# A change to a kernel

A Trainium2 kernel in raw Bass. Each change is traced through the code before it is run; then its result is given, and at the end why.

## The inputs

From the reference program:

~~~python
D_MODEL = 2048
BATCH = 1
SEQ = 256
DEPTH = 1
GRID_W = 64
CTX_LEN = 256
EPS = 1e-6
F32 = jnp.float32
SSD_D_INNER = 2048
SSD_HEADDIM = 64
SSD_HEADS = SSD_D_INNER // SSD_HEADDIM
SSD_GROUPS = 4
SSD_STATE = 128
SSD_CHUNK = 128
SSD_CONV = 5
SSD_GN = SSD_GROUPS * SSD_STATE
SSD_XBC = SSD_D_INNER + 2 * SSD_GN
HY_WIDTH = 2048
HY_ORDER = 2
HY_SHORT = 3
HY_EMB = 33
HY_BANDS = (HY_EMB - 1) // 2
HY_FILTER_HIDDEN = 64
HY_DECAY_TARGET = 1e-2
HY_FAST_DECAY_PCT = 0.3
HY_SLOW_DECAY_PCT = 1.5
N_BRANCH = 2
COL_Z = 0
COL_XBC = COL_Z + SSD_D_INNER
COL_DT = COL_XBC + SSD_XBC
COL_HY = COL_DT + 2 * SSD_HEADS
COL_GATE = COL_HY + (HY_ORDER + 1) * HY_WIDTH
IN_COLS = COL_GATE + N_BRANCH * D_MODEL
MOE_GROUPS = 4
MOE_PER_GROUP = 4
MOE_EXPERTS = MOE_GROUPS * MOE_PER_GROUP
MOE_HIDDEN = 512
MOE_TOPK = 2
kernel_name = 'hybrid_ssd_hyena_hmoe_dit_block'
~~~

The reference program's inputs, by name, type and shape:

~~~text
x: float32 [1, 256, 2048]
c: float32 [1, 2048]
ctx: float32 [1, 256, 2048]
c_ctx: float32 [2048]
ada_w: float32 [1, 2048, 12288]
ada_b: float32 [1, 12288]
norm1_g: float32 [1, 2048]
w_in: float32 [1, 2048, 15424]
ssd_conv_w: float32 [1, 5, 3072]
ssd_conv_b: float32 [1, 3072]
ssd_dt_bias: float32 [1, 2, 32]
ssd_a_log: float32 [1, 2, 32]
ssd_d: float32 [1, 32]
ssd_norm_g: float32 [1, 2048]
w_ssd_out: float32 [1, 2048, 2048]
hy_conv_w: float32 [1, 3, 6144]
hy_conv_b: float32 [1, 6144]
hy_f_w1: float32 [1, 33, 64]
hy_f_b1: float32 [1, 64]
hy_f_freq1: float32 [1, 64]
hy_f_w2: float32 [1, 64, 64]
hy_f_b2: float32 [1, 64]
hy_f_freq2: float32 [1, 64]
hy_f_w3: float32 [1, 64, 8192]
hy_bias: float32 [1, 2, 2048]
w_hy_out: float32 [1, 2048, 2048]
gate_b: float32 [1, 4096]
w_o: float32 [1, 2048, 2048]
norm2_g: float32 [1, 2048]
moe_w_rg: float32 [1, 2048, 4]
moe_b_rg: float32 [1, 4]
moe_w_re: float32 [1, 2048, 16]
moe_b_re: float32 [1, 16]
moe_w_gate: float32 [1, 16, 2048, 512]
moe_w_up: float32 [1, 16, 2048, 512]
moe_w_down: float32 [1, 16, 512, 2048]
final_g: float32 [2048]
~~~

## The kernel

This version passes the check below. Parts that the changes do not touch are left out, as marked.

~~~python
import math
from contextlib import ExitStack
import numpy as np
import concourse.bass as bass
from concourse import mybir
F32 = mybir.dt.float32
F32R = mybir.dt.float32r
ACT = mybir.ActivationFunctionType
ALU = mybir.AluOpType
AX_X = mybir.AxisListType.X
ds = bass.ds
P = 128
D = 2048
L = 256
KT = D // P
TT = L // P
# ... lines 17 to 30 left out
EXPERTS, PER, HID = 16, 4, 512
MG = EXPERTS // PER
SUB = 1024
RAW, HL = 8, 4
# ... lines 35 to 83 left out
        self.sem, self.base, self.i, self.per, self.local = sem, 0, None, 0, 0
# ... lines 85 to 94 left out
        self.base, self.local, self.i, self.per = self.base + self.local - start * per, 0, i, per
    def leave(self, end):
        assert self.local == self.per, (self.local, self.per)
        self.base, self.local, self.i = self.base + end * self.per, 0, None
# ... lines 99 to 102 left out
class Stream:
    def __init__(self, k, sem):
        self.k, self.done = k, 0
        self.full = [sem(f"raw_full{s}") for s in range(RAW)]
        self.w_used, self.hi_ready, self.lo_ready = sem("w_used"), sem("hi_ready"), sem("lo_ready")
        self.base = 0
    def slot(self, j, a):
        return self.k.raw[:, j % RAW, :].rearrange("p (a n) -> p a n", a=a)
    def hi(self, j, a):
        return self.k.w_hi[:, j % HL, :].rearrange("p (a n) -> p a n", a=a)
    def lo(self, j, a):
# ... lines 114 to 119 left out
        base = self.base if used is self.lo_ready else 0
# ... lines 121 to 139 left out
    def split_lo(self, dve, i, per, j):
        dve.wait_ge(self.hi_ready, i * per + (j + 1 + self.base))
        dve.tensor_tensor(self.k.w_lo[:, j % HL, :], self.k.raw[:, j % RAW, :],
                          self.k.w_hi[:, j % HL, :].bitcast(F32), ALU.subtract).then_inc(self.lo_ready, 1)
# ... lines 144 to 147 left out
def build(nc, io, consts):
    ctx = ExitStack()
    with ctx:
# ... lines 151 to 169 left out
        k.own = Steps(sem("dve_own"))
        k.psum = [ctx.enter_context(nc.psum_tensor(f"bank{b}", [P, 512], F32)) for b in range(8)]
        k.raw = place("raw", [P, RAW, SUB])
# ... lines 173 to 180 left out
        k.ident, k.upper, k.lower, k.below, k.above, k.ones = (k.tri[:, n, :] for n in range(6))
# ... lines 182 to 184 left out
        k.small = place("small", [P, 64])
        k.hmid = place("hmid", [P, L])
        free = addr[0]
        st = Stream(k, sem)
# ... lines 189 to 221 left out
        full = place("p1_full", [P, 4, 512], at=k.where["p1_toks"][0])
        xt = place("p1_xt", [P, 2, KT, L], at=k.where["h_lo"][0])
# ... lines 224 to 263 left out
        with nc.Block() as block:
# ... lines 265 to 305 left out
            def _(pe):
# ... lines 307 to 335 left out
                def tokens(kt):
                    if kt >= 4:
                        pe.wait_ge(s.xt, kt - 3)
                    for t in range(4):
                        tr = pe.transpose(k.psum[kt % 4][:, t * P:(t + 1) * P],
                                          toks[:, t, kt * P:(kt + 1) * P], k.ident)
                    tr.then_inc(s.tokT, 1)
                def project(kt):
                    m, kk = kt // 2, kt % 2
# ... lines 345 to 592 left out
        with nc.Block() as block:
# ... lines 594 to 633 left out
            def _(pe):
# ... lines 635 to 682 left out
                def turn(i, p):
                    pe.wait_ge(s.silud, i * 4 + 2 * p + 4)
                    pe.wait_ge(s.tok_copied, i * 4 + 2 * p + 2)
                    for c in range(2):
                        for t in range(4):
                            tr = pe.transpose(k.psum[4 + 2 * p + c][:, t * P:(t + 1) * P],
# ... lines 689 to 719 left out
            def _(act):
# ... lines 721 to 759 left out
                def split(i, j):
                    beside_full(act, i, 2 * j)
                    act.wait_ge(st.w_used, i * 8 + (j + 1 + st.base))
                    act.activation(k.w_hi[:, j % HL, :], k.raw[:, 2 * j % RAW, :], ACT.Copy).then_inc(st.hi_ready, 1)
                def row(i):
# ... lines 765 to 767 left out
                    act.activation(grow[0:32, :], k.psum[4][0:32, :], ACT.Copy).then_inc(s.grow, 1)
# ... lines 769 to 783 left out
                act.wait_ge(st.w_used, 8 + HL)
# ... lines 785 to 804 left out
            def _(dve):
# ... lines 806 to 828 left out
                def tokens(i, p):
                    for c in range(2):
                        dve.wait_ge(s.turned, i * 4 + 2 * p + c + 5)
# ... lines 832 to 873 left out
                def split(i, j):
                    dve.wait_ge(st.hi_ready, i * 8 + (j + 1 + st.base))
                    dve.tensor_tensor(k.w_lo[:, j % HL, :], k.raw[:, 2 * j % RAW, :],
                                      k.w_hi[:, j % HL, :].bitcast(F32), ALU.subtract).then_inc(st.lo_ready, 1)
# ... lines 878 to 948 left out
        with nc.Block() as block:
# ... lines 950 to 1044 left out
            def _(act):
                act.sem_inc(s.ada_row, 1)
                def vector_row(v):
                    act.wait_ge(s.ada_used, 32 * v + 32)
                    act.wait_ge(s.ada_made, 2 * v + 2)
                    act.activation(arow[:], k.psum[0][:], ACT.Copy).then_inc(s.ada_row, 1)
                for g in range(GROUPS):
                    act.wait_ge(s.ydone, g + 1)
                    act.activation(bgt[:], k.xbc_act[:, ds(g, 1), 0:L].rearrange("p a n -> p (a n)"), ACT.Copy)
                    act.activation(cgt[:], k.ct[:, ds(g, 1), :].rearrange("p a n -> p (a n)"),
                                   ACT.Copy).then_inc(s.staged, 1)
# ... lines 1056 to 1167 left out
        k.ys_hi = place("ys_hi", [P, KT, L], F32R, at=free)
        k.ys_lo = place("ys_lo", [P, KT, L], F32R, at=after("ys_hi"))
# ... lines 1170 to 1176 left out
        (z.gate, z.yz, z.sq, z.ms, z.root, z.scaled, z.turned, z.full, z.hi, z.lo, z.sig, z.kept, z.kept0) = sems(
# ... lines 1178 to 1222 left out
        (s.zeroed, s.tables, s.w3, s.decay, s.padded, s.summed, s.conved, s.folded, s.turned,
         s.tcopied, s.hgen, s.hmul, s.nabs, s.nadd, s.nsum, s.bfly, s.kmm, s.kcopy, s.umm, s.prod, s.vmm,
         s.z2, s.full, s.hi, s.merged, s.pool) = sems(
# ... lines 1226 to 1233 left out
        with nc.Block() as block:
# ... lines 1235 to 1238 left out
            def _(pool):
                pool.wait_ge(z.lo, GROUPS)
# ... lines 1241 to 1251 left out
                def fold_v(i):
                    pool.wait_ge(s.conved, 6 * i + 2)
                    if i:
                        pool.wait_ge(s.turned, 2 * i)
                    pool.tensor_tensor(fold[:, :, 0, :], v[:, :, 0:P], v[:, :, 255:127:-1], ALU.add)
                    pool.tensor_tensor(fold[:, :, 1, :], v[:, :, 0:P], v[:, :, 255:127:-1],
                                       ALU.subtract).then_inc(s.folded, 1)
                def fold_z(i):
                    pool.wait_ge(s.z2, i + 1)
                    pool.wait_ge(s.turned, 2 * i + 1)
                    pool.tensor_tensor(fold[:, :, 0, :], x1[:, :, 0:P], x1[:, :, 255:127:-1], ALU.add)
                    pool.tensor_tensor(fold[:, :, 1, :], x1[:, :, 0:P], x1[:, :, 255:127:-1],
                                       ALU.subtract).then_inc(s.folded, 1)
# ... lines 1265 to 1287 left out
            def _(pe):
                def z_round(i):
                    if i >= 2:
                        pe.wait_ge(z.gate, i - 1)
                    for j in range(8):
# ... lines 1293 to 1300 left out
                        mm.then_inc(st.w_used, 1)
                def z_turn(i):
                    pe.wait_ge(z.scaled, i + 1)
                    if i:
                        pe.wait_ge(z.full, i)
                    for c in range(4):
                        for t in range(TT):
                            tr = pe.transpose(k.psum[2 + c // 2][:, (c % 2) * L + t * P:(c % 2) * L + (t + 1) * P],
                                              gz[:, t, c * P:(c + 1) * P], k.ident)
                    tr.then_inc(z.turned, 1)
                def quarter(n, q, banks, a):
# ... lines 1312 to 1319 left out
                    mm.then_inc(st.w_used, 1)
                def out_slab(n):
# ... lines 1322 to 1328 left out
                    if b < 2:
                        pe.wait_ge(z.lo, q + 1)
# ... lines 1331 to 1344 left out
                def project(b):
# ... lines 1346 to 1349 left out
                    for q in range(4):
# ... lines 1351 to 1367 left out
                        mm.then_inc(st.w_used, 1)
# ... lines 1369 to 1394 left out
                def turn(n):
                    pe.wait_ge(s.folded, n + 1)
                    if n % 2 == 0 and n:
                        pe.wait_ge(s.full, n // 2)
                    for part in range(2):
                        for c in range(4):
                            tr = pe.transpose(k.psum[4 + part][:, c * P:(c + 1) * P], fold[:, c, part, :], k.ident)
                    tr.then_inc(s.turned, 1)
# ... lines 1403 to 1439 left out
            def _(act):
                def gate(i):
                    act.wait_ge(st.w_used, 8 * i + 8 + HL + st.base)
                    if i:
                        act.wait_ge(z.turned, i)
# ... lines 1445 to 1453 left out
                def root(i):
                    act.wait_ge(z.ms, i + 1)
                    act.activation(nrm[:, 4:6], nrm[:, 2:4], ACT.Sqrt).then_inc(z.root, 1)
                def z_highs(i):
                    act.wait_ge(z.full, i + 1)
                    act.activation(k.ys_hi[:, 4 * i:4 * i + 4, :], full4[:], ACT.Copy).then_inc(z.hi, 1)
                def first_gate():
                    act.wait_ge(st.w_used, GATE0 + 4 + HL + st.base)
# ... lines 1462 to 1466 left out
                def keep(b):
                    act.wait_ge(st.w_used, OUT0 + (8 if b == 1 else 4 * b + 4) + HL + st.base)
# ... lines 1469 to 1490 left out
                def copy_out(b):
                    act.wait_ge(st.w_used, HY0 + 4 * b + 4 + HL + st.base)
# ... lines 1493 to 1512 left out
                def keep_spectrum(n):
                    for m in range(4):
                        act.wait_ge(s.kmm, 4 * n + m + 1)
                        act.activation(ktab[:, m, :], k.psum[6 + m % 2][:], ACT.Copy).then_inc(s.kcopy, 1)
                def keep_turned(n):
                    act.wait_ge(s.turned, n + 1)
# ... lines 1519 to 1523 left out
                def highs(i):
                    act.wait_ge(s.full, i + 1)
                    act.activation(k.ys_hi[:, 4 * i:4 * i + 4, :], x2[:], ACT.Copy).then_inc(s.hi, 1)
# ... lines 1527 to 1552 left out
            def _(dve):
# ... lines 1554 to 1557 left out
                def norm(i):
# ... lines 1559 to 1565 left out
                def z_lows(i):
                    dve.wait_ge(z.turned, i + 1)
                    if i:
                        dve.wait_ge(z.lo, i)
# ... lines 1570 to 1572 left out
                    ins.then_inc(z.full, 1)
                    dve.wait_ge(z.hi, i + 1)
                    dve.tensor_tensor(k.ys_lo[:, 4 * i:4 * i + 4, :], full4[:],
                                      k.ys_hi[:, 4 * i:4 * i + 4, :].bitcast(F32), ALU.subtract).then_inc(z.lo, 1)
                def first_out():
                    dve.wait_ge(z.sig, 1)
                    dve.wait_ge(st.w_used, OUT0 + 7 + HL + st.base)
# ... lines 1580 to 1601 left out
                def conv(b):
# ... lines 1603 to 1613 left out
                    if i and part == 2:
                        dve.wait_ge(s.hi, i)
# ... lines 1616 to 1650 left out
                def taps(n):
# ... lines 1652 to 1660 left out
                    dve.tensor_tensor(hs[:, 1:3, :], ktab[:, 0::2, :], ktab[:, 1::2, :], ALU.subtract).then_inc(s.bfly, 1)
# ... lines 1662 to 1694 left out
                def lows(i):
                    dve.wait_ge(s.hi, i + 1)
                    own.own(dve, dve.tensor_tensor(k.ys_lo[:, 4 * i:4 * i + 4, :], x2[:],
                                                   k.ys_hi[:, 4 * i:4 * i + 4, :].bitcast(F32), ALU.subtract))
                for i in range(5):
                    first, second = 2 * i - 2, 2 * i - 1
                    for pp in range(lanes(i)):
                        b = 6 * i + pp
                        splits(b)
                        if i and pp == 5:
                            scaled(second, x2).then_inc(s.full, 1)
# ... lines 1706 to 1730 left out
        WO0, MOE0 = 64, 96
        hh = k.where["h_hi"][0]
        mt_lo_at, gt1_at = hh, hh + 4 * KT * L
        gt1 = place("gt1", [P, D], at=hh)
# ... lines 1735 to 1738 left out
        xt8 = place("xt8", [P, KT, L], at=k.where["ys_lo"][0])
        g7 = place("p7_g", [P, 2, L], at=low)
        prod7 = place("p7_prod", [P, 2, L], at=after("p7_g"))
        tmp9 = place("p9_tmp", [P, TT, 512], at=after("p7_prod"))
        wr = place("p10_wr", [P, KT, MG + EXPERTS], at=after("p9_tmp"))
        wrs = place("p10_wrs", [P, KT, MG + EXPERTS], at=after("p10_wr"))
# ... lines 1745 to 1765 left out
        xs = place("xs", [P, 3, L], at=after("gx"))
# ... lines 1767 to 1773 left out
        cc = place("cc", [P, 3 * KT], at=after("halves8") + 32)
# ... lines 1775 to 1788 left out
        (s.gated, s.merged, s.in_b, s.in_c, s.in_g, s.hi9, s.lo9, s.read, s.xd) = sems(
# ... lines 1790 to 1847 left out
        with nc.Block() as block:
            @block.sync
            def _(sp):
# ... lines 1851 to 1862 left out
                for h in range(2):
                    for t in range(TT):
                        if t == 0:
                            sp.wait_ge(s.ready, 4 + h + 1)
                        else:
                            sp.wait_ge(s.norm, 19 + h + 1)
# ... lines 1869 to 1872 left out
            def _(pool):
                for n, src in enumerate((k.ada_rows[D:2 * D], k.ada_rows[2 * D:3 * D], io["norm2_g"][0])):
                    pool.dma_start(rows8[n * KT:(n + 1) * KT, :], src.rearrange("(r m) -> r m", m=P)).then_inc(s.in_c, 16)
                pool.dma_start(wr[:, :, 0:MG], wview(io["moe_w_rg"][0])).then_inc(s.in_c, 16)
                pool.dma_start(wr[:, :, MG:], wview(io["moe_w_re"][0])).then_inc(s.in_c, 16)
                pool.dma_start(br[:, 0:MG], io["moe_b_rg"][0].partition_broadcast(P)).then_inc(s.in_c, 16)
                pool.dma_start(br[:, MG:], io["moe_b_re"][0].partition_broadcast(P)).then_inc(s.in_c, 16)
                pool.dma_start(slots[:], consts["slots"]).then_inc(s.in_r, 16)
                pool.dma_start(k.above, consts["tri"][:, 4, :]).then_inc(s.in_r, 16)
# ... lines 1882 to 1885 left out
                pool.tensor_tensor(halves8[:], k.ident[:, 0:SM], k.ident[:, SM:P], ALU.add).then_inc(s.made, 1)
                pool.wait_ge(st.w_used, WO0 - 4 + HL + st.base)
                pool.dma_start(gt1[:], k.ada_rows[0:D].partition_broadcast(P)).then_inc(s.in_b, 16)
                pool.dma_start(k.x[:], io["x"][0].rearrange("(t p) d -> p t d", p=P)).then_inc(s.in_b, 16)
                pool.wait_ge(st.w_used, MOE0 + HL + st.base)
# ... lines 1891 to 1899 left out
            def _(pe):
                for n in range(WO0):
# ... lines 1902 to 1907 left out
                    for c in range(2):
                        for kk in range(4):
                            kt = 4 * (j % 4) + kk
                            a = ((k.h_hi[:, 0, kt, :], k.h_lo[:, 0, kt, :]) if j < 4 else
                                 (k.ys_hi[:, kt, :], k.ys_lo[:, kt, :]))
                            cols = slice(c * P, (c + 1) * P)
                            mm = mm3(pe, k.psum[2 * (j // 4) + c][:, 0:L],
                                     (st.hi(n, 4)[:, kk, cols], st.lo(n, 4)[:, kk, cols]), a, kt == 0, kt == KT - 1)
                    mm.then_inc(st.w_used, 1)
                    if n == 8:
                        pe.wait_ge(s.in_c, 112)
                        pe.transpose(k.psum[4][:, 0:3 * KT], rows8[0:3 * KT, :],
                                     k.tri[0:3 * KT, 0, 0:3 * KT]).then_inc(s.turned, 1)
                    if n == 24:
                        pe.wait_ge(s.wrs, 1)
                        for kt in range(KT):
                            mm = pe.matmul(k.psum[5][:, 0:MG + EXPERTS], k.ones, wrb[:, kt, :], start=(kt == 0),
                                           stop=(kt == KT - 1))
                        mm.then_inc(s.ones_mm, 1)
                pe.wait_ge(s.wrs, 2)
                def turn_x(i):
                    pe.wait_ge(s.xd, i + 1)
                    if i:
                        pe.wait_ge(s.xt, i)
                    for c in range(4):
                        for t in range(TT):
                            tr = pe.transpose(k.psum[c // 2][:, (c % 2) * L + t * P:(c % 2) * L + (t + 1) * P],
                                              k.x[:, t, (4 * i + c) * P:(4 * i + c + 1) * P], k.ident)
                    tr.then_inc(s.turned, 1)
                def logits(i):
                    pe.wait_ge(s.xt, i + 1)
                    for c in range(4):
                        kt = 4 * i + c
                        for t in range(TT):
                            mm = pe.matmul(k.psum[2 + t][:, 0:MG + EXPERTS], xt8[:, kt, t * P:(t + 1) * P], wrs[:, kt, :],
                                           start=(kt == 0), stop=(kt == KT - 1))
                    mm.then_inc(s.raw, 1)
                for n in range(WO0, MOE0):
                    i, j = (n - WO0) // 8, n % 8
                    if j == 0 and i >= 2:
# ... lines 1948 to 1966 stand in the diff
                    mm = pe.matmul(k.psum[4][:, t * P:(t + 1) * P], k.ones, diag[:, t, :], start=True, stop=True)
                mm.then_inc(s.ones_mm, 1)
# ... lines 1969 to 1979 stand in the diff
                    for t in range(TT):
                        mm = pe.matmul(k.psum[6 + kt % 2][:, 0:MID + SM], k.x[:, t, kt * P:(kt + 1) * P], pickr[:, t, :],
                                       start=(t == 0), stop=(t == TT - 1))
                    mm.then_inc(s.picked, 1)
                def turn_picks():
                    pe.wait_ge(s.picks, 3)
                    pe.wait_ge(s.lo, KT)
                    for q in range(LIGHT):
                        for t in range(TT):
                            c = 256 * (q % 2) + t * P
                            pe.transpose(k.psum[4 + q // 2][:, c:c + P], pick[:, t, q * P:(q + 1) * P], k.ident)
# ... lines 1991 to 1995 left out
                def acts(e, kt, t):
                    if large(e):
                        tok = slice(t * P, (t + 1) * P)
                        return k.ys_hi[:, kt, tok], k.ys_lo[:, kt, tok]
                    col = slice((e // PER - 2) * P, (e // PER - 1) * P)
# ... lines 2001 to 2004 left out
                def project(e, slab, q, bank):
                    n = slab(e, q)
                    pe.wait_ge(st.lo_ready, n + 1 + st.base)
                    for kk in range(2):
                        kt = 2 * q + kk
                        w = (st.hi(n, 2)[:, kk, :], st.lo(n, 2)[:, kk, :])
# ... lines 2011 to 2015 left out
                    mm.then_inc(st.w_used, 1)
# ... lines 2017 to 2024 left out
                def turn_hidden(e):
# ... lines 2026 to 2029 left out
                    for t in range(tiles_of(e)):
                        for ft in range(4):
                            tr = pe.transpose(k.psum[2 + t][:, ft * P:(ft + 1) * P], sg[:, t, ft * P:(ft + 1) * P], k.ident)
                    tr.then_inc(s.hidt, 1)
                def down(e, j):
# ... lines 2035 to 2062 left out
                    mm.then_inc(st.w_used, 1)
# ... lines 2064 to 2079 left out
                for kind, e, q in order:
                    if kind == GATE:
                        if e == 0:
                            pe.wait_ge(s.lo, 2 * q + 2)
# ... lines 2084 to 2114 left out
                    else:
                        if e == EXPERTS - 1 and q == 0:
# ... lines 2117 to 2121 left out
            def _(act):
                def in_highs(i):
                    act.wait_ge(s.merged, i + 1)
                    act.activation(in_hi[:, 2 * i:2 * i + 2, :], k.merged[:, 2 * i:2 * i + 2, :], ACT.Copy).then_inc(s.hi9, 1)
                for n in range(WO0):
                    st.split_hi(act, 0, 0, n)
                    i, j = n // 8, n % 8
                    if j == 7:
                        act.wait_ge(st.w_used, 8 * i + 4 + HL + st.base)
# ... lines 2131 to 2134 left out
                            ins = act.activation(g7[:, c, :], k.psum[c][:, 0:L], ACT.Sigmoid,
                                                 bias=k.vcol[:, bias:bias + 1])
                        ins.then_inc(s.gated, 1)
                    if j == 5 and i:
                        in_highs(i - 1)
# ... lines 2140 to 2145 stand in the diff
                                       accum_out=nsq[:, t, i:i + 1]).then_inc(s.norm, 1)
                def keep_xt(i):
                    act.wait_ge(s.turned, i + 2)
                    for c in range(2):
                        ins = act.activation(xt8[:, 4 * i + 2 * c:4 * i + 2 * c + 2, :].rearrange("p a n -> p (a n)"),
                                             k.psum[c][:], ACT.Copy)
                    ins.then_inc(s.xt, 1)
                for n in range(WO0, MOE0):
                    i, j = (n - WO0) // 8, n % 8
                    st.split_hi(act, 0, 0, n)
                    if i == 0 and j == 3:
                        in_highs(7)
                    if i and j == 5:
# ... lines 2159 to 2168 stand in the diff
                    act.wait_ge(s.full, kt + 1)
                    act.activation(k.ys_hi[:, kt, :], xs[:, kt % 3, :], ACT.Identity, bias=cc[:, kt:kt + 1]).then_inc(s.hi, 1)
                def picked_highs(kt):
                    act.wait_ge(s.picked, kt + 1)
                    if kt >= 2:
                        act.wait_ge(s.lt_lo, kt - 1)
                    own_gx = act.activation(gx[:, kt % 2, :], k.psum[6 + kt % 2][:, 0:MID + SM], ACT.Identity,
                                            bias=cc[:, kt:kt + 1], scale=cc[:, KT + kt:KT + kt + 1])
                    own_gx.then_inc(s.gx, 1)
                    act.wait_ge(s.gx, kt + 1)
                    act.activation(mt_hi[:, kt, :], gx[:, kt % 2, 0:MID], ACT.Copy)
                    act.activation(lt[:, kt, 0:SM], gx[:, kt % 2, MID:MID + SM], ACT.Copy).then_inc(s.lt_hi, 1)
# ... lines 2181 to 2183 left out
                def silu(e):
                    act.wait_ge(st.w_used, gate_slab(e, 7) + 1 + HL + st.base)
                    if e:
                        act.wait_ge(s.hidt, e)
                    for t in range(tiles_of(e)):
                        ins = act.activation(sg[:, t, :], k.psum[t][:], ACT.Copy if little(e) else ACT.Silu)
# ... lines 2190 to 2195 left out
                def hidden_hi(e):
                    if e:
                        act.wait_ge(st.w_used, down_slab(e - 1, 7) + 1 + HL + st.base)
                    if little(e):
                        act.wait_ge(s.hsm, e // 2 + 1)
                        act.activation(hidt_hi[:, :, 0:SM], gs[:], ACT.Copy).then_inc(s.hidt_hi, 1)
                        return
                    act.wait_ge(s.hidt, e + 1)
                    for t in range(tiles_of(e)):
                        ins = act.activation(hidt_hi[:, :, t * P:(t + 1) * P],
                                             k.psum[2 + t][:].rearrange("p (f n) -> p f n", f=4), ACT.Copy)
                    ins.then_inc(s.hidt_hi, 1)
                def light_highs(q):
                    if q:
                        act.wait_ge(s.spread, 8 * q)
                    for n in range(4):
                        cols = slice(n * 512, (n + 1) * 512)
                        if q == LIGHT - 1:
                            act.wait_ge(s.ready, n + 1)
                            act.activation(lout_hi[:, cols], lout[:, cols], ACT.Copy).then_inc(s.lhi, 1)
                        elif q:
                            act.wait_ge(st.w_used, down_slab(PER * (q + 2) - 1, 2 * n + 1) + 1 + HL + st.base)
                            act.activation(lout_hi[:, cols], k.psum[4 + n][:], ACT.Copy).then_inc(s.lhi, 1)
                        else:
                            act.wait_ge(s.summed, 4 * BOTH - 3 + n)
                            act.activation(lout_hi[:, cols], lout[:, cols], ACT.Copy).then_inc(s.lhi, 1)
# ... lines 2222 to 2261 left out
                for part, (c0, c1) in enumerate(((0, 1024), (1024, 1536), (1536, 2048))):
                    for t in range(TT):
                        act.wait_ge(s.h2, (c1 // 512 - 1) * 2 + t + 1)
                        act.activation(squares[:, t, c0:c1], k.x[:, t, c0:c1], ACT.Square,
                                       accum_out=nsq[:, t, part:part + 1]).then_inc(s.norm, 1)
                act.wait_ge(s.norm, 17)
                act.activation(rms, ms, ACT.Sqrt).then_inc(s.norm, 1)
                act.wait_ge(s.norm, 19)
                for h in range(2):
                    cols = slice(h * SUB, (h + 1) * SUB)
                    act.wait_ge(s.made, MADE + 2 * h + 2)
                    act.activation(k.x[:, 1, cols], k.macc[:, 1, cols], ACT.Copy, scale=rstd[:, 1:2]).then_inc(s.norm, 1)
            @block.vector
            def _(dve):
                own = k.own
                def do(ins):
                    own.own(dve, ins)
                R20 = MG + EXPERTS
                def router_columns():
                    dve.wait_ge(s.turned, 1)
# ... lines 2282 to 2286 left out
                    dve.tensor_tensor(wrb[:], wr[:], cc[:, 0:KT].unsqueeze(2).to_broadcast([P, KT, R20]),
                                      ALU.mult).then_inc(s.wrs, 1)
                def merge(i):
                    dve.wait_ge(s.gated, i + 1)
                    dve.wait_ge(st.w_used, 8 * i + 8 + HL + st.base)
# ... lines 2292 to 2296 left out
                def in_lows(i):
                    dve.wait_ge(s.hi9, i + 1)
                    tiles = slice(2 * i, 2 * i + 2)
                    dve.tensor_tensor(in_lo[:, tiles, :], k.merged[:, tiles, :], in_hi[:, tiles, :].bitcast(F32),
                                      ALU.subtract).then_inc(s.lo9, 1)
                for n in range(WO0):
                    st.split_lo(dve, 0, 0, n)
# ... lines 2304 to 2307 left out
                    if n == 30:
                        dve.wait_ge(s.ones_mm, 1)
                        dve.tensor_tensor(br[:], br[:], k.psum[5][:, 0:R20], ALU.add).then_inc(s.wrs, 1)
                    if n % 8 == 6 and n > 8:
                        in_lows(n // 8 - 1)
                def residual(i):
                    dve.wait_ge(st.w_used, WO0 + 8 * i + 8 + HL + st.base)
                    cols = slice(i * 512, (i + 1) * 512)
                    if i:
                        dve.wait_ge(s.xd, i)
                    for t in range(TT):
                        ins = dve.tensor_tensor(tmp9[:, t, :], k.psum[4 + 2 * (i % 2) + t][:], gt1[:, cols], ALU.mult)
                    ins.then_inc(s.read, 1)
                    dve.wait_ge(s.read, i + 1)
                    for t in range(TT):
                        ins = dve.tensor_tensor(k.x[:, t, cols], k.x[:, t, cols], tmp9[:, t, :], ALU.add)
                    ins.then_inc(s.xd, 1)
                for n in range(WO0, MOE0):
                    i, j = (n - WO0) // 8, n % 8
                    st.split_lo(dve, 0, 0, n)
                    if i == 0 and j == 2:
                        merge(7)
                    if i == 0 and j == 4:
                        in_lows(7)
                    if i and j == 3:
# ... lines 2333 to 2339 stand in the diff
                dve.sem_inc(s.norm, 1)
                dve.wait_ge(s.norm, 10)
                do(dve.reciprocal(rstd, rms))
# ... lines 2343 to 2349 stand in the diff
                                             in1=br[:, 0:MG], op0=ALU.mult, op1=ALU.add)
                    ins = dve.scalar_tensor_tensor(out=r[:, t, 64:80], in0=k.psum[2 + t][:, MG:R20],
                                                   scalar=rstd[:, t:t + 1], in1=br[:, MG:], op0=ALU.mult, op1=ALU.add)
                do(ins)
# ... lines 2354 to 2359 left out
                rank, mine, myrank, heavy, hcomb = (r[:, :, a:b] for a, b in ((40, 44), (44, 47), (48, 51), (52, 53), (84, 88)))
                def first_of(top, onehot, values):
                    do(dve.tensor_reduce(top, values, AX_X, ALU.max))
                    do(dve.tensor_tensor(onehot, values, wide(top, 4), ALU.is_equal))
# ... lines 2364 to 2374 stand in the diff
                do(dve.tensor_reduce(ctop, counts, AX_X, ALU.max))
                do(dve.tensor_tensor(eq, counts, ctop.to_broadcast([P, 4]), ALU.is_equal))
                do(dve.tensor_tensor(eq, eq, pri, ALU.mult))
# ... lines 2378 to 2383 stand in the diff
                do(dve.tensor_tensor(eq, eq, rpri, ALU.mult))
                do(dve.tensor_reduce(lcut, eq, AX_X, ALU.max))
                do(dve.tensor_tensor(sel[:, 2, :], eq, lcut.to_broadcast([P, 4]), ALU.is_equal))
                do(dve.tensor_tensor(rest, most, sel[:, 2, :], ALU.add))
# ... lines 2388 to 2391 left out
                do(dve.tensor_tensor(cut2, cut2, cut1, ALU.subtract))
                do(dve.tensor_scalar(first[:, 1:2], lcut, float(PER), -float(PER), ALU.mult, ALU.add))
                do(base_of(2, cut1))
                do(base_of(3, cut2))
# ... lines 2396 to 2406 stand in the diff
                                                r[:, t, 44 + q:45 + q], ALU.is_equal, ALU.mult)
                do(ins)
                for t in range(TT):
# ... lines 2410 to 2437 stand in the diff
                    do(dve.reciprocal(gw, total))
                    for g in range(MG):
                        dst = ing if g == 0 else picked
                        do(dve.tensor_tensor(dst, r[:, :, 64 + PER * g:64 + PER * (g + 1)], wide(r[:, :, 16 + g:17 + g], PER),
# ... lines 2442 to 2447 left out
                    do(dve.tensor_tensor(r[:, :, 60:61], v2, v1, ALU.subtract))
# ... lines 2449 to 2469 left out
                def hidden(e):
                    dve.wait_ge(st.w_used, up_slab(e, 7) + 1 + HL + st.base)
# ... lines 2472 to 2487 left out
                def hidden_lo(e):
                    dve.wait_ge(s.hidt_hi, e + 1)
                    if little(e):
                        dve.tensor_tensor(hidt_hi[:, :, SM:P], gs[:], hidt_hi[:, :, 0:SM].bitcast(F32),
                                          ALU.subtract).then_inc(s.hidt_lo, 1)
# ... lines 2493 to 2498 left out
                def add_up(e, n):
                    dve.wait_ge(st.w_used, down_slab(e, 2 * n + 1) + 1 + HL + st.base)
                    if e > 1:
                        dve.wait_ge(s.summed, 4 * e + n - 7)
                    cols = slice(n * 512, (n + 1) * 512)
# ... lines 2504 to 2516 left out
                def read_light(q):
                    for n in range(4):
                        cols = slice(n * 512, (n + 1) * 512)
                        dve.wait_ge(s.lhi, 4 * q + n + 1)
                        dve.tensor_tensor(lout_lo[:, cols], k.psum[4 + n][:] if q else lout[:, cols],
                                          lout_hi[:, cols].bitcast(F32), ALU.subtract).then_inc(s.lread, 1)
# ... lines 2523 to 2530 left out
                def gated_sum(step):
                    n, t = step // 4, step // 2 % 2
                    cols = slice(n * 512, (n + 1) * 512)
                    if step == 0:
                        dve.wait_ge(s.in_g, 16)
                        dve.wait_ge(s.added, 8 * (LIGHT - 1))
                    if step % 2 == 0:
# ... lines 2538 to 2548 stand in the diff
                        if q < 7:
                            token(2 * q + 2)
                            token(2 * q + 3)
                        if q:
# ... lines 2553 to 2609 left out
                def light_full(n):
                    cols = slice(n * 512, (n + 1) * 512)
                    dve.wait_ge(st.w_used, down_slab(EXPERTS - 1, 2 * n + 1) + 1 + HL + st.base)
                    dve.tensor_tensor(lout[:, cols], k.psum[4 + n][:], gt2[:, cols], ALU.mult).then_inc(s.ready, 1)
                def light_low(n):
# ... lines 2615 to 2617 left out
                    dve.tensor_tensor(lout_lo[:, cols], lout[:, cols], lout_hi[:, cols].bitcast(F32),
                                      ALU.subtract).then_inc(s.lread, 1)
# ... lines 2620 to 2637 left out
                dve.wait_ge(s.norm, 16)
                do(dve.tensor_reduce(ms, nsq[:, :, 0:3], AX_X, ALU.add))
                do(dve.tensor_scalar(ms, ms, 1.0 / D, EPS, ALU.mult, ALU.add))
                dve.sem_inc(s.norm, 1)
                dve.wait_ge(s.norm, 18)
                do(dve.reciprocal(rstd, rms))
                dve.sem_inc(s.norm, 1)
# ... lines 2645 to 2668 left out
~~~

## The check

Each version is built for the chip and then run in the instruction-level simulator with its race detector on. The run must end, and the outputs must be finite and agree with the reference within bounds. A version can fail by a data race, a semaphore race, a deadlock, NaN or inf, wrong values, a read of memory that it has not written, or a refusal by the build. The simulator fills memory that was never written with NaN and refuses most reads of bytes that still belong to an earlier tile.

## Change 1, to the kernel above

~~~diff
--- before.py
+++ after.py
@@ -1948,19 +1948,35 @@
                         pe.wait_ge(s.read, i - 1)
                     pe.wait_ge(st.lo_ready, n + 1 + st.base)
                     pe.wait_ge(s.lo9, j + 1)
-                    for kk in range(2):
-                        kt = 2 * j + kk
-                        for t in range(TT):
+                    by_tile = n == MOE0 - 1
+                    for a in range(2):
+                        for b in range(2):
+                            t, kk = (a, b) if by_tile else (b, a)
+                            kt = 2 * j + kk
                             tok = slice(t * P, (t + 1) * P)
                             mm = mm3(pe, k.psum[4 + 2 * (i % 2) + t][:], (in_hi[:, kt, tok], in_lo[:, kt, tok]),
                                      (st.hi(n, 2)[:, kk, :], st.lo(n, 2)[:, kk, :]), kt == 0, kt == KT - 1)
+                        if by_tile and a == 0:
+                            mm.then_inc(s.raw, 1)
                     mm.then_inc(st.w_used, 1)
                     if i and j == 3:
                         turn_x(i - 1)
                     if i and j == 5:
                         logits(i - 1)
-                turn_x(3)
-                logits(3)
+                pe.wait_ge(s.xt, 3)
+                for t in range(TT):
+                    pe.wait_ge(s.xd, 4 + t)
+                    for c in range(4):
+                        tr = pe.transpose(k.psum[c // 2][:, (c % 2) * L + t * P:(c % 2) * L + (t + 1) * P],
+                                          k.x[:, t, (12 + c) * P:(13 + c) * P], k.ident)
+                        if t and c % 2:
+                            tr.then_inc(s.turned, 1)
+                pe.wait_ge(s.xt, 5)
+                for c in range(4):
+                    for t in range(TT):
+                        mm = pe.matmul(k.psum[2 + t][:, 0:MG + EXPERTS], xt8[:, 12 + c, t * P:(t + 1) * P],
+                                       wrs[:, 12 + c, :], start=False, stop=(c == 3))
+                mm.then_inc(s.raw, 1)
                 pe.wait_ge(s.diag, 1)
                 pe.wait_ge(s.read, 4)
                 for t in range(TT):
@@ -1969,11 +1985,12 @@
                 pe.wait_ge(s.picks, 1)
                 pe.wait_ge(s.in_r, 32)
                 tot = k.psum[3]
-                pe.matmul(tot[:, 64:68], k.above, r[:, 0, 16:20], start=True, stop=True)
-                pe.matmul(tot[:, 68:72], k.ones, r[:, 0, 16:20], start=True, stop=False)
-                pe.matmul(tot[:, 68:72], k.above, r[:, 1, 16:20], start=False, stop=True)
                 pe.matmul(tot[:, 72:76], k.ones, r[:, 0, 16:20], start=True, stop=False)
                 pe.matmul(tot[:, 72:76], k.ones, r[:, 1, 16:20], start=False, stop=True).then_inc(s.raw, 1)
+                ranks = k.psum[2]
+                pe.matmul(ranks[:, 64:68], k.above, r[:, 0, 16:20], start=True, stop=True)
+                pe.matmul(ranks[:, 68:72], k.ones, r[:, 0, 16:20], start=True, stop=False)
+                pe.matmul(ranks[:, 68:72], k.above, r[:, 1, 16:20], start=False, stop=True).then_inc(s.raw, 1)
                 def gather(kt):
                     if kt >= 2:
                         pe.wait_ge(s.gx, kt - 1)
@@ -2140,6 +2157,8 @@
                 def squares_of(i):
                     act.wait_ge(s.xd, i + 1)
                     for t in range(TT):
+                        if i == 3 and t:
+                            act.wait_ge(s.xd, 5)
                         if i + t:
                             act.wait_ge(s.norm, 2 * i + t)
                         act.activation(junk8[:], k.x[:, t, i * 512:(i + 1) * 512], ACT.Square,
@@ -2159,10 +2178,13 @@
                         squares_of(i - 1)
                     if i and j == 7:
                         keep_xt(i - 1)
+                act.wait_ge(s.norm, 4)
+                act.activation(k.small[:, 30:32], k.small[:, 0:2], ACT.Sqrt)
                 squares_of(3)
+                act.wait_ge(s.turned, 6)
+                act.activation(xt8[:, 14:16, :].rearrange("p a n -> p (a n)"), k.psum[1][:], ACT.Copy).then_inc(s.xt, 1)
                 act.wait_ge(s.norm, 9)
                 act.activation(rms, ms, ACT.Sqrt).then_inc(s.norm, 1)
-                keep_xt(3)
                 act.wait_ge(s.ract, 1)
                 act.activation(r[:, :, 8:12], r[:, :, 0:4], ACT.Exp).then_inc(s.ract, 1)
                 def token_highs(kt):
@@ -2333,7 +2355,20 @@
                         if i == 1:
                             dve.wait_ge(s.in_b, 32)
                         residual(i - 1)
-                residual(3)
+                dve.wait_ge(s.xd, 3)
+                for t in range(TT):
+                    last_cols = slice(3 * 512, 4 * 512)
+                    if t == 0:
+                        dve.wait_ge(s.raw, 4)
+                        do(dve.tensor_tensor(tmp9[:, t, :], k.psum[6 + t][:], gt1[:, last_cols], ALU.mult))
+                    else:
+                        dve.wait_ge(st.w_used, MOE0 + HL + st.base)
+                        dve.tensor_tensor(tmp9[:, t, :], k.psum[6 + t][:], gt1[:, last_cols], ALU.mult).then_inc(s.read, 1)
+                        dve.wait_ge(s.read, 4)
+                    dve.tensor_tensor(k.x[:, t, last_cols], k.x[:, t, last_cols], tmp9[:, t, :],
+                                      ALU.add).then_inc(s.xd, 1)
+                dve.wait_ge(s.turned, 5)
+                dve.tensor_copy(xt8[:, 12:14, :].rearrange("p a n -> p (a n)"), k.psum[0][:]).then_inc(s.xt, 1)
                 dve.wait_ge(s.norm, 8)
                 do(dve.tensor_reduce(ms, nsq, AX_X, ALU.add))
                 do(dve.tensor_scalar(ms, ms, 1.0 / D, EPS, ALU.mult, ALU.add))
@@ -2343,7 +2378,7 @@
                 for t in range(TT):
                     ins = dve.tensor_scalar(diag[:, t, :], k.ident, rstd[:, t:t + 1], None, ALU.mult)
                 ins.then_inc(s.diag, 1)
-                dve.wait_ge(s.raw, 4)
+                dve.wait_ge(s.raw, 5)
                 dve.wait_ge(s.made, 2)
                 for t in range(TT):
                     dve.scalar_tensor_tensor(out=r[:, t, 4:8], in0=k.psum[2 + t][:, 0:MG], scalar=rstd[:, t:t + 1],
@@ -2364,11 +2399,28 @@
                     do(dve.tensor_tensor(onehot, onehot, over_tokens(pri, 4), ALU.mult))
                     do(dve.tensor_reduce(cut, onehot, AX_X, ALU.max))
                     do(dve.tensor_tensor(onehot, onehot, wide(cut, 4), ALU.is_equal))
+                def token_scaled(kt):
+                    if kt == 0:
+                        dve.wait_ge(s.ones_mm, 2)
+                    if kt >= 3:
+                        dve.wait_ge(s.hi, kt - 2)
+                        dve.wait_ge(s.lo, kt - 2)
+                    dve.scalar_tensor_tensor(out=xs[:, kt % 3, :], in0=xt8[:, kt, :], scalar=cc[:, KT + kt:KT + kt + 1],
+                                             in1=k.psum[4][:, 0:L], op0=ALU.mult, op1=ALU.mult).then_inc(s.full, 1)
+                def token_lows(kt):
+                    dve.wait_ge(s.hi, kt + 1)
+                    dve.scalar_tensor_tensor(out=k.ys_lo[:, kt, :], in0=xs[:, kt % 3, :], scalar=cc[:, kt:kt + 1],
+                                             in1=k.ys_hi[:, kt, :].bitcast(F32), op0=ALU.add,
+                                             op1=ALU.subtract).then_inc(s.lo, 1)
+                def token(kt):
+                    if kt + 1 < KT:
+                        token_scaled(kt + 1)
+                    token_lows(kt)
                 first_of(top, og, lg)
                 dve.sem_inc(s.picks, 1)
                 do(dve.tensor_tensor(r[:, :, 0:4], lg, wide(top, 4), ALU.subtract))
                 dve.sem_inc(s.ract, 1)
-                dve.wait_ge(s.raw, 5)
+                dve.wait_ge(s.raw, 6)
                 counts = k.psum[3][:, 72:76]
                 def base_of(q, c):
                     return dve.tensor_scalar(first[:, q:q + 1], c, -float(PER), float(PER * MG), ALU.mult, ALU.add)
@@ -2378,6 +2430,9 @@
                 do(dve.tensor_reduce(hcut, eq, AX_X, ALU.max))
                 do(base_of(0, hcut))
                 dve.sem_inc(s.first, 1)
+                token_scaled(0)
+                token(0)
+                token(1)
                 do(dve.tensor_tensor(most, eq, hcut.to_broadcast([P, 4]), ALU.is_equal))
                 do(dve.tensor_reduce(ctop, counts, AX_X, ALU.min))
                 do(dve.tensor_tensor(eq, counts, ctop.to_broadcast([P, 4]), ALU.is_equal))
@@ -2396,11 +2451,13 @@
                 dve.sem_inc(s.first, 1)
                 do(dve.tensor_tensor(sel[:, 0, :], rest, cut1.to_broadcast([P, 4]), ALU.is_equal))
                 do(dve.tensor_tensor(sel[:, 1, :], rest, cut2.to_broadcast([P, 4]), ALU.is_equal))
-                do(dve.tensor_copy(rank, k.psum[3][:, 64:72].rearrange("p (t n) -> p t n", t=TT)))
+                dve.wait_ge(s.raw, 7)
+                do(dve.tensor_copy(rank, k.psum[2][:, 64:72].rearrange("p (t n) -> p t n", t=TT)))
                 for dst, of in ((mine, og), (myrank, rank)):
                     do(dve.tensor_tensor(of_sel[:], of.unsqueeze(2).to_broadcast([P, TT, LIGHT, MG]),
                                          sel.unsqueeze(1).to_broadcast([P, TT, LIGHT, MG]), ALU.mult))
                     do(dve.tensor_reduce(dst, of_sel[:], AX_X, ALU.add))
+                st.split_lo(dve, 0, 0, MOE0)
                 for t in range(TT):
                     for a, n, q in ((0, P, 0), (P, P, 1), (MID, SM, 2), (MID + SM, SM, 2)):
                         ins = dve.tensor_scalar(pick[:, t, a:a + n], slots[:, 0:n], r[:, t, 48 + q:49 + q],
@@ -2410,28 +2467,11 @@
                     ins = dve.tensor_scalar(pickr[:, t, :], pick[:, t, 0:MID + SM], rstd[:, t:t + 1], None, ALU.mult)
                 do(ins)
                 dve.sem_inc(s.picks, 1)
-                def token_scaled(kt):
-                    if kt == 0:
-                        dve.wait_ge(s.ones_mm, 2)
-                    if kt >= 3:
-                        dve.wait_ge(s.hi, kt - 2)
-                        dve.wait_ge(s.lo, kt - 2)
-                    dve.scalar_tensor_tensor(out=xs[:, kt % 3, :], in0=xt8[:, kt, :], scalar=cc[:, KT + kt:KT + kt + 1],
-                                             in1=k.psum[4][:, 0:L], op0=ALU.mult, op1=ALU.mult).then_inc(s.full, 1)
-                def token_lows(kt):
-                    dve.wait_ge(s.hi, kt + 1)
-                    dve.scalar_tensor_tensor(out=k.ys_lo[:, kt, :], in0=xs[:, kt % 3, :], scalar=cc[:, kt:kt + 1],
-                                             in1=k.ys_hi[:, kt, :].bitcast(F32), op0=ALU.add,
-                                             op1=ALU.subtract).then_inc(s.lo, 1)
                 def picked_lows(kt):
                     dve.wait_ge(s.lt_hi, kt + 1)
                     dve.tensor_tensor(mt_lo[:, kt, :], gx[:, kt % 2, 0:MID], mt_hi[:, kt, :].bitcast(F32), ALU.subtract)
                     dve.tensor_tensor(lt[:, kt, SM:P], gx[:, kt % 2, MID:MID + SM], lt[:, kt, 0:SM].bitcast(F32),
                                       ALU.subtract).then_inc(s.lt_lo, 1)
-                def token(kt):
-                    if kt + 1 < KT:
-                        token_scaled(kt + 1)
-                    token_lows(kt)
                 def group_weights():
                     dve.wait_ge(s.ract, 2)
                     do(dve.tensor_reduce(total, r[:, :, 8:12], AX_X, ALU.add))
@@ -2538,11 +2578,9 @@
                         do(dve.tensor_tensor(k.macc[:, t, cols], k.macc[:, t, cols], gt2[:, cols], ALU.mult))
                     else:
                         do(dve.tensor_tensor(k.x[:, t, cols], k.x[:, t, cols], k.macc[:, t, cols], ALU.add))
-                token_scaled(0)
-                token(0)
-                token(1)
                 for n, (kind, e, q) in enumerate(order, MOE0):
-                    st.split_lo(dve, 0, 0, n)
+                    if n > MOE0:
+                        st.split_lo(dve, 0, 0, n)
                     if e >= EXPERTS - 2 and kind != DOWN and q % 2:
                         gated_sum(8 * (e - EXPERTS + 2) + (4 if kind == UP else 0) + q // 2)
                     if kind == GATE and e == 0:
~~~

### Trace

1. Hunks in order.
- PE, Wo loop: for n = 95 the order becomes token tile outer and kk inner, with an extra `s.raw` increment after tile 0. Banks 6 and 7.
- PE tail: `turn_x(3)` and `logits(3)` are written out with waits on `s.xd` 4 and 5, two `s.turned` increments, a wait on `s.xt` 5, and a last `s.raw`.
- PE router: counts go first in bank 3 cols 72:76, then ranks in bank 2 cols 64:72, each with its own `s.raw`.
- ACT: `squares_of(3)` waits `s.xd` 5 for t=1. A Sqrt on `k.small` is added. `keep_xt(3)` shrinks to bank 1.
- DVE: `residual(3)` is split per tile, and bank 0 is copied into xt8[12:14]. The raw waits become 5, 6 and 7. Tokens 0 and 1 move ahead of the cuts, and `split_lo` of MOE0 moves ahead of the picks.

2. n=95: i=3, j=7, so kt is 14 and 15. With by_tile, a=0 gives t=0 with kk=0,1, then a=1 gives t=1 with kk=0,1. For n=64..94, (b,a) gives kk=a and t=b, the old order. The stop flag falls on kt=15 for each tile. The `s.raw` increment sits on the last matmul of tile 0, and `w_used` sits on a different, later instruction. The Trainium skill's TensorE page says matmuls complete in program order, so bank 6 is final at that increment.

3. Values of `s.raw`: `logits(0..2)` run at n=77, 85 and 93 and give 1, 2, 3. Tile 0 of n=95 gives 4, the final logits 5, counts 6, ranks 7. DVE waits 4, 5, 6, 7 in that order. All increments are PE's, so no wait can be met by a different set.

4. DVE residual: `dve.wait_ge(s.xd, 3)` frees tmp9. For t=0 it waits raw 4 and multiplies bank 6 under `do`, so the add sees finished tmp9[0]. PE may be writing bank 7 then, which is another bank. For t=1 it waits `w_used` at MOE0+HL+base; the old `residual(3)` gave WO0+32 = 96 = MOE0, the same. The multiply takes `s.read` from 3 to 4, it is waited, and the add raises `s.xd` to 5. PE's later `pe.wait_ge(s.read, 4)` covers bank 7, and bank 6 through the earlier own wait.

5. Transposes: PE waits `s.xt` 3 (`keep_xt(2)`, at n=95 on ACT), then xd 4 for t=0 and 5 for t=1. The sources k.x[:, t, 1536:2048] are what each add wrote. Bank c//2, columns (c%2)*256+t*128, cover both banks. The increments at t=1, c=1 and c=3 take `s.turned` from 4 (one for rows8, three for turn_x) to 5 and 6. At 5 all four blocks of bank 0 are in; at 6, bank 1 too. DVE reads bank 0 while PE writes bank 1, which is no collision.

6. Is `s.xt` ambiguous now that two engines raise it? It starts at 3, then ACT and DVE add one each in either order. The only wait above 3 is `pe.wait_ge(s.xt, 5)`, which needs both. The wait for 3 precedes the transposes that permit those increments. It is sound. Each copy is [P,512] into two xt8 tiles, 12:14 and 14:16, matching `keep_xt(3)`.

7. Final logits: `start=False` for kt 12..15 is what `kt == 0` gave. Between `logits(2)` and here no printed matmul touches banks 2 and 3, so accumulation stands.

8. Cycle around the tail? ACT `squares_of(3)` needs xd 4, 5 and norm 6, 7. ACT then waits turned 6, which needs only xt 3 and xd. DVE waits turned 5, then norm 8, then adds norm 9 for ACT's rms. Nothing waits backwards. For t=1 ACT reads k.x tile 1 after xd 5, which closes that read.

9. The added Sqrt reads k.small[:, 0:2] and writes 30:32. Who wrote 0:2? The layout of k.small is left out. `act.wait_ge(s.norm, 4)` fits nsq[:, 0, 0:2] living there: norm 1..4 are (i0,t0), (i0,t1), (i1,t0), (i1,t1), so both columns would be complete. The result at 30:32 has no printed reader. The owner of those bytes cannot be confirmed.

10. Ranks in bank 2: DVE reads logits from banks 2 and 3 under `do(ins)` before `dve.sem_inc(s.picks, 1)`, and PE waits picks 1. So neither the counts nor the ranks overlap a logit read. After raw 6 DVE reads only banks 3 and 4 while PE finishes ranks in bank 2; `dve.wait_ge(s.raw, 7)` precedes the copy of bank 2. The PSUM page says a start clears bits over the bank, not data. Cols 64:68 are a finished single matmul, and 68:72 open and accumulate with nothing between. Ranks still read r[:, :, 16:20] during the DVE cuts; the printed cuts write eq, most, sel, first, rest, ctop, hcut, lcut and cut2, and og is needed afterwards for `mine`, so it stays intact.

11. Tokens moved up. `token_scaled(0)` waits `ones_mm` 2: n=24 gave 1, and the diag matmuls into bank 4 give 2, before PE waits picks. xt8 is complete by raw 5. xs slots 0, 1 and 2 are first uses. `token_lows(0)` may overwrite xt8 tile 0 through ys_lo, but `s.hi` 1 follows `s.full` 1, after the read. PE's reads of xt8 ended at raw 5. The definitions now precede the calls.

12. Could DVE wait on ACT while ACT waits on DVE? ACT's Exp needs ract 1, given before raw 6. DVE then waits hi 1 and hi 2; full reaches 3 by token(1). If ACT first runs `split_hi` of slab 96, it needs that load, whose address comes from first[0], signalled by `sem_inc(s.first, 1)` just before the tokens. ACT's issue order there is left out. In the old DVE order tokens 0 and 1 also preceded `split_lo(MOE0)`, but picks 2 preceded them. An ACT wait on picked data ahead of token 0 would hang; the printed code shows none.

13. `split_lo` of slab 96 waits hi_ready 97+base, after `s.hi` 2 is already satisfied. The w_lo slot is 96%4=0, last used by slab 92; `hi_ready` follows ACT's `w_used` wait. `if n > MOE0` skips the duplicate, so `lo_ready` still rises once per slab. PE's gate on slab 96 writes a low bank after xt 5, away from banks 2 and 3 still being read.

14. Later users of `s.xd`, `s.turned` or `s.raw` in left-out lines (Pool's tail for one) are not visible. Every printed wait was renumbered consistently. The riskiest new access is the ranks write into bank 2 beside DVE's work, closed by picks 1 and `dve.wait_ge(s.raw, 7)`. What stays uncertain is the k.small scratch and ACT's unseen order. The forecast is that the version passes.

Verdict before the run: it passes the check (chance of passing: 77 in 100).

### Result

The version passed the check. It also gave the right result on a Trainium2 chip.

## Why change 1 passed

A near version failed with a data race:

~~~text
PsumBankConflict: PSUM bank conflict (core 0): DVE READ(bank3) and the earlier PE WRITE(bank3) both use PSUM bank 3, partitions 0-31, and nothing orders them: the earlier instruction is PE instruction #7879 and engine DVE is only synchronized with PE instructions through #7876.
Prior Instruction I-15967 :  PE Matmult out=[dt.float32@bank3_set+68:[[512, 128], [1, 4]]] in=[dt.float32@router_11832_set+112:[[192, 128], [1, 4]], dt.float32@tri_53_set+512:[[768, 128], [1, 128]]] start_tensor_calc=False stop_tensor_calc=True tile_size=(128, 128) tile_position=(0, 0)  update:S[p10_raw]++1
[cut]
~~~

From that version to this one:

~~~diff
--- before.py
+++ after.py
@@ -1988,7 +1988,8 @@
                 pe.matmul(tot[:, 72:76], k.ones, r[:, 0, 16:20], start=True, stop=False)
                 pe.matmul(tot[:, 72:76], k.ones, r[:, 1, 16:20], start=False, stop=True).then_inc(s.raw, 1)
-                pe.matmul(tot[:, 64:68], k.above, r[:, 0, 16:20], start=True, stop=True)
-                pe.matmul(tot[:, 68:72], k.ones, r[:, 0, 16:20], start=True, stop=False)
-                pe.matmul(tot[:, 68:72], k.above, r[:, 1, 16:20], start=False, stop=True).then_inc(s.raw, 1)
+                ranks = k.psum[2]
+                pe.matmul(ranks[:, 64:68], k.above, r[:, 0, 16:20], start=True, stop=True)
+                pe.matmul(ranks[:, 68:72], k.ones, r[:, 0, 16:20], start=True, stop=False)
+                pe.matmul(ranks[:, 68:72], k.above, r[:, 1, 16:20], start=False, stop=True).then_inc(s.raw, 1)
                 def gather(kt):
                     if kt >= 2:
@@ -2452,5 +2453,5 @@
                 do(dve.tensor_tensor(sel[:, 1, :], rest, cut2.to_broadcast([P, 4]), ALU.is_equal))
                 dve.wait_ge(s.raw, 7)
-                do(dve.tensor_copy(rank, k.psum[3][:, 64:72].rearrange("p (t n) -> p t n", t=TT)))
+                do(dve.tensor_copy(rank, k.psum[2][:, 64:72].rearrange("p (t n) -> p t n", t=TT)))
                 for dst, of in ((mine, og), (myrank, rank)):
                     do(dve.tensor_tensor(of_sel[:], of.unsqueeze(2).to_broadcast([P, TT, LIGHT, MG]),
~~~

The place that could most easily have broken is the split of the router totals. DVE now goes on at `dve.wait_ge(s.raw, 6)`, which only the counts matmul meets, and reads `counts = k.psum[3][:, 72:76]` while PE may still be running the three rank matmuls.

`ranks = k.psum[2]` keeps those writes out of bank 3. DVE's logit reads of bank 2 end before `dve.sem_inc(s.picks, 1)`, for which PE waits. DVE reads the ranks only after `dve.wait_ge(s.raw, 7)`.

The near version wrote the ranks to `tot`, which is bank 3. Its message names a write at `bank3_set+68` that updates `p10_raw`, PE #7879. That is the third rank matmul. DVE was synchronized only through #7876, the closing counts matmul. The message does not name the DVE instruction; it is likely one of the reads of `counts`.

The deciding rule is in the PSUM skill page and in the message: two engines need an order per bank and quadrant, even for disjoint columns. Before the change all these matmuls shared bank 3 safely, because the only increment sat on the last of them and DVE waited for it.

The trace in hindsight. The forecast was right. Step 10 decided it: after raw 6 DVE reads banks 3 and 4 while PE writes bank 2, with picks 1 before and raw 7 after. Recounted, `s.raw` runs 1, 2, 3 at n = 77, 85, 93, then 4 to 7, and `s.turned` goes from 4 to 6.

Step 9 guessed the layout of `k.small`, step 10 that `og` occupies r[:, :, 16:20], and steps 12 and 14 rested on left-out lines. The result settles that this run had no hang on ACT's order and no flagged misuse of the `k.small` scratch. Step 10 did not say outright that ranks left in bank 3 would conflict, which the near version shows.

To carry over. When one completion increment over several matmuls is split so that a reader may start earlier, check that the matmuls after the first increment write no PSUM bank which that reader still uses, whatever their columns.
